# A change to a kernel

A Trainium2 kernel in Tile. Each change is traced through the code before it is run; then its result is given, and at the end why.

## The inputs

From the reference program:

~~~python
D_MODEL = 2048
BATCH = 1
SEQ = 256
DEPTH = 1
N_MIXERS = 2
HEAD_DIM = 128
GDN_QK_HEADS = D_MODEL // HEAD_DIM
GDN_V_HEADS = 2 * GDN_QK_HEADS
GDN_CONV = 4
GDN_CHUNK = 64
GDN_DQK = GDN_QK_HEADS * HEAD_DIM
GDN_DV = GDN_V_HEADS * HEAD_DIM
GDN_CONV_CH = 2 * GDN_DQK + GDN_DV
GDN_IN = GDN_CONV_CH + GDN_DV + 2 * GDN_V_HEADS
NSA_Q_HEADS = D_MODEL // HEAD_DIM
NSA_KV_HEADS = NSA_Q_HEADS // 4
NSA_GROUP = NSA_Q_HEADS // NSA_KV_HEADS
N_BRANCH = 3
CMP_LEN = 32
CMP_STRIDE = 16
SLC_LEN = 64
SLC_TOP = 16
WINDOW = 512
NSA_QBLOCK = 64
NSA_DQ = NSA_Q_HEADS * HEAD_DIM
NSA_DKV = NSA_KV_HEADS * HEAD_DIM
NSA_IN = NSA_DQ + 6 * NSA_DKV + NSA_Q_HEADS * N_BRANCH
_FF_RAW = -(-8 * D_MODEL // 3)
D_FF = -(-_FF_RAW // 256) * 256
ROPE_THETA = 10000.0
POS_OFFSET_MAX = 32768
LN_EPS = 1e-5
NORM_EPS = 1e-6
ALPHA_DN = (2 * DEPTH) ** 0.25
BETA_DN = (8 * DEPTH) ** -0.25
CHUNK = 64
CONV_WIDTH = D_MODEL
CONV_K = 3
SSM_WIDTH = D_MODEL // 2
SSM_GROUP = 16
SSM_STATE = 64
def setup_inputs(seed=0):
    out = dict(first_inputs(seed))
    for name, value in second_inputs(seed + 1).items():
        if name != "x":
            out[name + "_2"] = value
    return out
def setup_inputs(seed=0):
    import zlib
    import numpy as np
    out = dict(_drawn_inputs(seed))
    spreads = {}
    factors = {'mod_b': 4.884,
     'ln_b': 3.617,
     'gdn_norm_w': 3.353,
     'norm_g_2': 5.887,
     'a_re_2': 64.0,
     'a_im_2': 64.0,
     'log_dt_2': 64.0,
     'b_re_2': 64.0,
     'b_im_2': 64.0,
     'c_re_2': 64.0,
     'c_im_2': 64.0,
     'b_glu_2': 200.0,
     'final_g_2': 22.039,
     'd_skip_2': 4.817,
     'w_glu_2': 7.005,
     'w_out_b_2': 4.262}
    for name, (base, spread) in spreads.items():
        noise = np.random.default_rng([zlib.crc32(name.encode()), seed]).standard_normal(out[name].shape)
        drawn = base * np.exp(spread * noise) if base else spread * noise
        out[name] = __import__('jax').numpy.asarray(drawn.astype(out[name].dtype))
    for name, factor in factors.items():
        out[name] = (out[name] * factor).astype(out[name].dtype)
    return out
~~~

## The kernel

This version passes the check below. Parts that the changes do not touch are left out, as marked.

~~~python
import math
from contextlib import ExitStack
import numpy as np
import concourse.bass as bass
import concourse.tile as tile
from concourse import mybir
F32 = mybir.dt.float32
F32R = mybir.dt.float32r
I32 = mybir.dt.int32
AF = mybir.ActivationFunctionType
OP = mybir.AluOpType
T = 256
D = 2048
KD = D // 128
NQK = 16
NV = 32
NG = 8
HG = NV // NG
DFF = 5632
KF = DFF // 128
U = 4
ALPHA = 2.0 ** 0.25
LN_EPS = 1e-5
# ... lines 24 to 30 stand in the diff
    return [("z", 64 + HG * g + i) for i in range(HG)]
# ... lines 32 to 38 stand in the diff
KO = 14
OGB = 8
QKB = 8
BVB = 12
MAB = 4
FG = KF // 2
IN2 = {"v": 0, "bg": 16, "cg": 32, "za": 48, "u": 64, "zb": 72, "ga": 80, "gb": 96}
FFN_KO = [("gu", f + h * KF) for f in range(KO // 2) for h in range(2)]
TWO_KO = [IN2["u"] + i for i in range(8)] + [IN2[n] + f for f in range(2) for n in ("v", "cg", "bg", "za")][:6]
def plan():
    units = []
    def add(blocks):
        for i in range(0, len(blocks), U):
            units.append(blocks[i:i + U])
# ... lines 53 to 59 stand in the diff
    outer("gu", [ft for _, ft in FFN_KO])
    for g in range(2):
        f0 = KO // 2 if g == 0 else FG
        add([("gu", kt, f + h * KF) for f in range(f0, FG * (g + 1)) for h in range(2) for kt in range(KD)])
        add([("gd", kt, ft) for ft in range(KD) for kt in range(FG * g, FG * (g + 1))])
    outer("wi", TWO_KO)
    add([("wi", kt, IN2[n] + f) for f in range(1, 16) for n in ("v", "cg", "bg", "za")
         if IN2[n] + f not in TWO_KO for kt in range(KD)])
    add([b for f in range(8) for b in [("wg", kt, f) for kt in range(8)]
         + [("wi", kt, IN2["zb"] + f) for kt in range(KD)]])
    add([b for f in range(16) for b in [("wi", kt, IN2["ga"] + f) for kt in range(KD)]
         + [("wa", kt, f) for kt in range(16)] + [("wi", kt, IN2["gb"] + f) for kt in range(KD)]
         + [("wb", kt, f) for kt in range(8)]])
    add([("wo", kt, f) for f in range(16) for kt in range(16)])
    return units
def rsqrt(nc, pool, dst, src, n, name):
    i = pool.tile([128, 8], I32, tag="rsi", name=name + "i")[:, :n]
    h = pool.tile([128, 8], F32, tag="rsh", name=name + "h")[:, :n]
    t = pool.tile([128, 8], F32, tag="rst", name=name + "t")[:, :n]
    y = pool.tile([128, 8], F32, tag="rsy", name=name + "y")[:, :n]
    v = nc.vector
    v.tensor_scalar(i, src.bitcast(I32), 1, None, op0=OP.logical_shift_right)
    v.tensor_scalar(y.bitcast(I32), i, -1.0, 1597463007.0, op0=OP.mult, op1=OP.add)
    v.tensor_scalar(h, src, -0.5, None, op0=OP.mult)
    for k in range(3):
        v.tensor_tensor(t, y, y, op=OP.mult)
        v.tensor_tensor(t, t, h, op=OP.mult)
        v.scalar_tensor_tensor(dst if k == 2 else y, t, 1.5, y, op0=OP.add, op1=OP.mult)
# ... lines 88 to 96 left out
    X, N, P, I = view(x), view(n), view(p), view(i)
# ... lines 98 to 107 left out
    v.tensor_scalar(I, I, 23, None, op0=OP.logical_shift_left)
    v.scalar_tensor_tensor(dst, P, 1.0, I.bitcast(F32), op0=OP.add, op1=OP.mult)
# ... lines 110 to 112 left out
    def tile(self, shape, dtype, name=None):
        v = self.t[:shape[0], self.i, :int(np.prod(shape[1:]))]
        self.i += 1
        return v if dtype == F32 else v.bitcast(dtype)
class Timed:
    def __init__(self, eng, name, K):
        self.eng, self.name, self.K = eng, name, K
# ... lines 120 to 131 left out
    def __init__(self, gen, low, t, free=False):
        self.gen, self.low, self.ready, self.free = gen, low, t, free
class Kernel:
# ... lines 135 to 139 left out
        self.slots, self.slot_of, self.nslot = [0.0] * 5, {}, 0
# ... lines 141 to 144 left out
        self.wpool = pool(name="wpool", bufs=1)
        self.big = pool(name="big", bufs=1)
# ... lines 147 to 150 left out
        self.raw, self.hl = {}, {}
# ... lines 152 to 154 left out
        self.m_open = []
        self.nfront = 0
        self.alive = {}
    def load_to(self, n):
        n = min(n, len(self.units))
        while self.loaded < n:
            u = self.loaded
            nb = len(self.units[u])
            r = self.wpool.tile([128, U, 128], F32, tag="raw", name="raw", bufs=self.RAW)
            w = self.A["w"]
            src = bass.AP(tensor=w.tensor, offset=w.offset + int(self.off[u]),
# ... lines 166 to 169 left out
    def split_to(self, n):
        n = min(n, len(self.units))
        while self.split_done < n:
# ... lines 173 to 181 left out
            eng = self.nc.vector if vec <= max(now, self.t["gpsimd"]) + 0.12 + c * 0.0022 else self.nc.gpsimd
# ... lines 183 to 198 left out
    def mm3(self, ps, key, xh, xl, start, stop):
        h, l = self.block(key)
        t = self.nc.tensor
        t.matmul(ps, lhsT=h, rhs=xh, start=start, stop=False, skip_group_check=True)
        t.matmul(ps, lhsT=h, rhs=xl, start=False, stop=False, skip_group_check=True)
        t.matmul(ps, lhsT=l, rhs=xh, start=False, stop=stop, skip_group_check=True)
    def job(self, ps, name, ft, kts, xh, xl, clear=True):
        for i, kt in enumerate(kts):
            self.mm3(ps, (name, kt, ft), xh(kt), xl(kt), clear and i == 0, i == len(kts) - 1)
# ... lines 208 to 212 left out
        after = max([self.there.get(x, 0.0) for x in names[name == "tensor":]])
# ... lines 214 to 238 left out
    def add(self, gen, low=False, free=False):
        self.gens.append(Side(gen, low, self.t["tensor"], free))
    def front(self, gen):
        self.gens.insert(self.nfront, Side(gen, False, self.t["tensor"]))
        self.nfront += 1
# ... lines 244 to 275 left out
    def ahead(self, dst, src, eng=None):
# ... lines 277 to 280 left out
    def get(self, tag, n):
        while self.alive.get(tag, 0) >= n:
            yield None
        self.alive[tag] = self.alive.get(tag, 0) + 1
        rel = self.released.setdefault(tag, [0.0] * n)
        t = rel.pop(0)
        if self.cur and t > self.cur.ready:
            self.at(t)
            yield 1
    def put(self, tag, k=1):
        self.alive[tag] -= k
        self.released[tag] += [self.cur.ready if self.cur else self.t["tensor"]] * k
    def flag(self, key):
        self.flags[key] = self.cur.ready if self.cur else self.t["tensor"]
    def wait(self, *keys):
        while not all(k in self.flags for k in keys):
            yield None
        t = max([self.flags[k] for k in keys], default=0.0)
        if t > self.cur.ready:
            self.at(t)
            yield 1
    def need(self, *keys):
        self.idle(lambda: all(k in self.flags for k in keys), keys)
        self.t["tensor"] = max(self.t["tensor"], *[self.flags[k] for k in keys])
    def ps_m(self, shape=(128, 2, T), name="psm", readers=1):
        if len(self.m_open) >= 3:
            self.idle(lambda: self.m_open[0][0] <= 0, "ps_m")
            self.m_open.pop(0)
        self.m_open.append([readers])
        return self.psum.tile(list(shape), F32, tag="m", name=name, bufs=3)
    def ps_done(self, e):
        if e:
            e[0] -= 1
    def ps_s(self, shape=(128, 512), name="pss"):
        p = self.psum.tile(list(shape), F32, tag="s", name=name, bufs=5)
        self.slot_of = {n: i for n, i in self.slot_of.items() if i != self.nslot % 5}
        self.slot_of[p[:].tensor.name] = self.nslot % 5
        self.nslot += 1
        return p
# ... lines 320 to 322 left out
    def constants(self):
        nc, A, c = self.nc, self.A, self.const
        def get(name, shape, eng=None):
            t = c.tile(shape, F32, name="c_" + name)
            (eng or nc.scalar).dma_start(t[:], A[name])
            return t
        self.cvec = get("cvec", [128, KD])
        self.modb = get("modb", [128, 6, KD])
        self.ident = get("ident", [128, 128])
        self.mask = get("mask", [128, 128])
        nc.vector.tensor_scalar(self.mask[:], self.mask[:], 8192.0, -8192.0, op0=OP.mult, op1=OP.add)
        self.convw = get("convw", [128, 64, 4])
        self.small = get("small", [128, 1])
# ... lines 336 to 339 left out
        self.lng = get("lng", [128, 2, KD])
        self.lnb = get("lnb", [128, 2, KD])
        self.gains = get("gains", [128, 2, KD])
        self.convw2 = get("convw2", [128, 16, 3])
        self.s5d = get("s5d", [128, 8])
        self.bglu = get("bglu", [128, 8])
        nc.vector.tensor_scalar(self.bglu[:], self.bglu[:], 0.5, None, op0=OP.mult)
# ... lines 347 to 352 stand in the diff
        nc.scalar.activation(self.cond[:], self.cvec[:], AF.Silu)
        self.modv = c.tile([128, 6, KD], F32, name="modv")
        nc.vector.tensor_scalar(self.modb[:, 1], self.modb[:, 1], 1.0, None, op0=OP.add)
# ... lines 356 to 358 left out
    def modulate(self, sp):
# ... lines 360 to 362 left out
        def load(i):
            kt, q = divmod(i, 4)
            if kt < KD:
                m = sp.tile([128, 4, 256], F32, tag="mod", name="mod", bufs=9)
                mods[i] = m, self.ahead(m[:], self.A["moda"][kt, :, 4 * q:4 * q + 4])
                if q == 3:
                    xs[kt] = sp.tile([128, T], F32, tag="x", name="x", bufs=3)
# ... lines 370 to 373 left out
        for kt in range(KD):
# ... lines 375 to 392 left out
            x = xs.pop(kt)
            g.tensor_tensor(two[0][:], two[0][:], acc[1][:], op=OP.add)
            yield 1
            ps = self.ps_s((128, 2, 128))
            for s in range(2):
                for i, a in enumerate((acc[0], two[0])):
                    nc.tensor.matmul(ps[:, s], lhsT=a[:, 128 * s:128 * s + 128], rhs=self.ones[:],
                                     start=i == 0, stop=i == 1, skip_group_check=True)
            mv = self.modv
# ... lines 402 to 430 stand in the diff
        self.bv, self.E, self.cols = {}, {}, {}
        self.Mt, self.At, self.kg, self.TT, self.md = {}, {}, {}, {}, {}
        self.bgd = self.dram.tile([NV, T], F32, name="bgd")
        self.bgc = self.const.tile([128, 2, 64], F32, name="bgc")
        self.egl = self.const.tile([128, NV], F32, name="egl")
        self.egc1 = self.const.tile([128, NV], F32, name="egc1")
# ... lines 437 to 454 stand in the diff
        self.add(self.modulate(sp))
        for n, kts in enumerate(START_K):
            self.need(*[("h", kt) for kt in kts])
            if n == len(START_K) - 1:
                exp_exact(nc, sp, self.nal, self.nal, ([128, NV], lambda t: t[:]), "e2")
# ... lines 460 to 462 left out
                self.gp = gctx.enter_context(tc.tile_pool(name="gdn", bufs=1))
                self.add(self.gemv((2, 3, 4, 5)), low=True)
                for g in range(NG):
                    self.add(self.g_decay(g))
# ... lines 467 to 478 stand in the diff
            self.front(self.consumer(kind, ft, ps[:, 0], self.m_open[-1]))
    def hold(self, tag, n):
        for _ in self.get(tag, n):
            assert False, tag
    def consumer(self, kind, ft, ps, ent):
        if kind == "ba":
            return self.gates(ps, ent)
        if kind in "kq":
            return self.conv_qk(ps, ent, ft, kind, ft % 16)
        return self.conv_v(ps, ent, ft) if kind == "v" else self.z_gate(ps, ent, ft - 64)
    def conv_qk(self, ps, ent, ft, kind, i):
        if i not in self.qk:
            self.qk[i] = None
            yield from self.get("qk", QKB)
            self.qk[i] = self.qkp.tile([128, 2, T], F32, tag="qk", name="qk", bufs=QKB)
# ... lines 494 to 510 left out
    def conv_v(self, ps, ent, ft):
# ... lines 512 to 517 left out
        yield from self.wait("gates")
# ... lines 519 to 529 left out
    def z_gate(self, ps, ent, h):
        g, i = divmod(h, HG)
        if i == 0 and g not in self.og:
            yield from self.get("og", OGB)
            self.og[g] = self.ogp.tile([128, HG, T], F32, tag="og", name="og", bufs=OGB)
# ... lines 535 to 544 left out
        raw = scr[0:64, 28:32].rearrange("p a b -> p (a b)")
# ... lines 546 to 572 left out
        v.tensor_tensor(x, x, self.bcast(self.nal, 2, NV), op=OP.mult)
# ... lines 574 to 595 left out
    def g_decay(self, g):
        nc = self.nc
        yield from self.wait("rows", ("kq", g - 1) if g else "rows")
        E = self.gp.tile([128, HG, 2, 128], F32, tag="E", name="E")
        b = self.bgd
        src = bass.AP(tensor=b.tensor, offset=b[:].offset + HG * g * T, ap=[[0, 128], [1, HG * T]])
# ... lines 602 to 614 left out
    def g_kq(self, g):
# ... lines 616 to 618 left out
        yield from self.wait(*[(k, q0 + i) for k in "kq" for i in range(2)])
        yield from self.get("cols", 5)
        yield from self.get("sq", 1)
        sq = self.gp.tile([128, 2, 2, T], F32, tag="sq", name="sq")
# ... lines 623 to 636 left out
        yield from self.wait("gates")
        cl = self.gp.tile([128, 4, HG, 2], F32, tag="cl", name="cl", bufs=5)
        hs = slice(HG * g, HG * g + HG)
        for s in range(2):
            rk = r[:, s, 0, :, None].to_broadcast([128, 2, 2])
# ... lines 642 to 661 left out
        EB = self.gp.tile([128, HG, 2, 128], F32, tag="sq", name="EB")
# ... lines 663 to 665 left out
        yield from self.wait(("E", g))
# ... lines 667 to 671 left out
        for i in range(2):
            qk = self.qk[q0 + i]
# ... lines 674 to 703 left out
    def g_solve(self):
# ... lines 705 to 723 left out
        for g in range(NG):
# ... lines 725 to 729 left out
            yield from self.wait(("kq", g))
# ... lines 731 to 754 left out
    def relayout(self, g):
        yield from self.get("TT", 1)
        TT = self.gp.tile([128, 8, 64], F32, tag="TT", name="TT")
        for b in range(2):
            src = bass.AP(tensor=self.xd.tensor, offset=self.xd[:].offset + b * 4096,
# ... lines 760 to 764 left out
    def g_chain(self, g):
# ... lines 766 to 768 left out
        yield from self.wait(("solve", g), ("chain", g - 1) if g else ("solve", g), *[("v", h) for h in hs])
# ... lines 770 to 778 left out
        for s in range(2):
            rr = [self.bv[h][:, s] for h in hs]
# ... lines 781 to 832 left out
        sq = gp.tile([128, 2, HG, 128], F32, tag="sq", name="osq")
# ... lines 834 to 838 left out
        f = gp.tile([128, 2, HG], F32, tag="of", name="of")
# ... lines 840 to 853 left out
        yield from self.wait(*[("z", h) for h in hs])
        og = self.og[g]
# ... lines 856 to 866 left out
    def gemv(self, vecs, chunk=256, kb=2):
# ... lines 868 to 880 left out
        for i, (vec, c, k) in enumerate(jobs):
# ... lines 882 to 898 left out
            p = self.ps_s((128, n, 128))
            for j in range(n):
                nc.tensor.matmul(p[:, j], lhsT=acc[:, j * 128:(j + 1) * 128], rhs=self.ones[:],
                                 start=True, stop=True)
            w = slice(n * c, n * c + n)
            v.tensor_tensor(self.modv[:, vec, w], p[:, :, 0], self.modb[:, vec, w], op=OP.add)
            if c == D // chunk - 1:
                self.flag(("mod", vec))
    def gdn_out(self):
        nc = self.nc
# ... lines 909 to 926 stand in the diff
            nc.sync.dma_start(t[:], self.A["xt"][:, 4 * q:4 * q + 4])
            yield 1
            yield 1
            v.tensor_scalar(t[:], t[:], ALPHA, None, op0=OP.mult)
            self.flag(("x", q))
# ... lines 932 to 1019 stand in the diff
    def ffn(self):
# ... lines 1021 to 1037 stand in the diff
            ah = fp.tile([128, FG, T], F32R, name="ah")
            al = fp.tile([128, FG, T], F32R, name="al")
            def act(f, ps, ent):
                yield from self.get("sg", 3)
                sg = fp.tile([128, T], F32, tag="sg", name="sg", bufs=3)
# ... lines 1043 to 1045 left out
                yield 1
                nc.scalar.activation(ah[:, f % FG], sg[:], AF.Copy)
                v.tensor_tensor(al[:, f % FG], sg[:], ah[:, f % FG].bitcast(F32), op=OP.subtract)
# ... lines 1049 to 1059 stand in the diff
            for g in range(2):
# ... lines 1061 to 1076 stand in the diff
        v, g = nc.vector, nc.gpsimd
        sc = Scratch(self.ogp.tile([128, 4, T], F32, tag="og", name="ang", bufs=OGB), 0)
        col = lambda name: pool.tile([128, 32], F32, tag="s5" + name, name="s5" + name)
# ... lines 1080 to 1086 left out
        are, aim = prm[:, 0], prm[:, 1]
# ... lines 1088 to 1173 left out
    def s5_scan(self, pool):
# ... lines 1175 to 1181 left out
        for part in range(2):
            t = pool.tile([128, 4, T], F32, tag="tab", name="btf", bufs=4)
            tf = t[:].rearrange("p a b -> p (a b)")
            nc.sync.dma_start(tf, self.s5bt[part].rearrange("p f c -> p (f c)"))
            hf = bth[:, part].rearrange("p f c -> p (f c)")
# ... lines 1187 to 1189 left out
        self.tab, self.py = {}, {}
# ... lines 1191 to 1193 left out
                t = pool.tile([128, 4, T], F32, tag="tab", name="tab", bufs=4)
# ... lines 1195 to 1198 left out
        for f in range(8):
            yield from self.wait(("u", f), *([("y", f - 1)] if f > 1 else []))
            if f + 1 < 8:
                yield from self.wait(*([("y", f - 1)] if f else []))
                table(f + 1)
            for r in range(4):
                self.add(self.s5_tile(pool, f, r))
                yield from self.wait(("s5", 4 * f + r - 1) if f or r else ("u", f))
    def s5_tile(self, pool, f, r):
# ... lines 1208 to 1213 left out
        for part in range(2):
            h, l = self.bth[rows, part, f], self.btl[rows, part, f]
            for i, (w, x) in enumerate(((h, self.uh), (h, self.ul), (l, self.uh))):
                nc.tensor.matmul(p[:, part], lhsT=w, rhs=x[rows, f], start=i == 0 and part == 0, stop=i == 2,
                                 skip_group_check=True)
# ... lines 1219 to 1247 left out
        u = self.uf[:, f]
# ... lines 1249 to 1251 left out
        nc.scalar.activation(t1, u, AF.Square)
        v.tensor_scalar(t1, t1, 0.044715, 1.0, op0=OP.mult, op1=OP.add)
        tt(v, t1, t1, u, OP.mult)
        nc.scalar.activation(t2, t1, AF.Tanh, scale=math.sqrt(2 / math.pi))
        v.scalar_tensor_tensor(u, t2, 1.0, u, op0=OP.add, op1=OP.mult)
        self.put("sx")
        self.flag(("y", f))
        yield 1
# ... lines 1260 to 1297 stand in the diff
            nc.scalar.activation(p[:], ps[:, 0], AF.Copy)
            v.tensor_tensor(p[:], p[:], ps[:, 1], op=OP.mult)
            ent[0] = 0
            yield 1
            acc = self.ya[f // 4][:, f % 4]
            nc.scalar.activation(acc, p[:], AF.Copy, scale=self.convw2[:, f, 2:3])
# ... lines 1304 to 1306 left out
            self.put("pc")
            self.flag(("cv", f))
            yield 1
        def conv_gate(f, ps, ent):
            yield from self.wait(("cv", f))
            yield from self.get("sz", 2)
            sz = sp.tile([128, T], F32, tag="sz", name="sz", bufs=2)
# ... lines 1314 to 1318 left out
            nc.gpsimd.tensor_tensor(acc, acc, sz[:], op=OP.mult)
            self.put("sz")
            self.flag(("ya", f))
# ... lines 1322 to 1335 stand in the diff
                    continue
                ps = self.ps_m()
                for h in range(2):
                    self.job(ps[:, h], "wi", IN2[names[h]] + f, range(KD), hk, lk)
                self.front((conv_in if w == 0 else conv_gate)(f, ps, self.m_open[-1]))
        self.need(*[("y", f) for f in range(8)])
        ybh = sp.tile([128, 8, T], F32R, tag="bth", name="ybh")
        ybl = sp.tile([128, 8, T], F32R, tag="btl", name="ybl")
        for q in range(2):
            w = slice(4 * q, 4 * q + 4)
            nc.scalar.activation(ybh[:, w], self.uf[:, w], AF.Copy, scale=0.5)
            v.scalar_tensor_tensor(ybl[:, w], self.uf[:, w], 0.5, ybh[:, w].bitcast(F32),
                                   op0=OP.mult, op1=OP.subtract)
        y2h = tp.tile([128, 8, T], F32R, tag="uh", name="y2h")
        y2l = tp.tile([128, 8, T], F32R, tag="ul", name="y2l")
        def glu(f, ps, ent):
            t = sp.tile([128, 2, T], F32, tag="glu", name="glu", bufs=2)
# ... lines 1353 to 1371 left out
        with tc.tile_pool(name="last", bufs=1) as lp:
# ... lines 1373 to 1381 left out
            def gated(f, w, ps, ent):
# ... lines 1383 to 1393 left out
                nc.scalar.activation(mh[:, f], t[:], AF.Copy, scale=0.5)
                v.scalar_tensor_tensor(ml[:, f], t[:], 0.5, mh[:, f].bitcast(F32), op0=OP.mult, op1=OP.subtract)
                self.put("gt", 2)
                self.flag(("m", f))
                yield 1
            for f in range(16):
                ps = self.ps_m()
                self.job(ps[:, 0], "wi", IN2["ga"] + f, range(KD), hk, lk)
                self.job(ps[:, 1], "wa", f, range(16), lambda k: yah[:, k], lambda k: yal[:, k])
                self.front(gated(f, 0, ps, self.m_open[-1]))
                ps = self.ps_m()
                self.job(ps[:, 0], "wi", IN2["gb"] + f, range(KD), hk, lk)
                self.job(ps[:, 1], "wb", f, range(8), lambda k: y2h[:, k], lambda k: y2l[:, k])
# ... lines 1407 to 1430 stand in the diff
    with ExitStack() as ctx:
        ctx.enter_context(tc.manual_schedule())
        K = Kernel(ctx, tc, A, stop, dbg)
        K.gvp = ctx.enter_context(tc.tile_pool(name="gvp", bufs=1))
        K.cpool = ctx.enter_context(tc.tile_pool(name="cpool", bufs=2))
        K.ogp = ctx.enter_context(tc.tile_pool(name="ogp", bufs=1))
        K.constants()
        K.gdn()
        if stop == "gdn":
            K.drain()
            for g in range(NG):
# ... lines 1442 to 1456 left out
def blocks_of(inp):
    src = {n: np.asarray(inp[k])[0] for n, k in
# ... lines 1459 to 1466 left out
        for i, (name, kt, ft) in enumerate(u):
# ... lines 1468 to 1527 left out
~~~

## The check

Each version is built for the chip and then run in the instruction-level simulator with its race detector on. The run must end, and the outputs must be finite and agree with the reference within bounds. A version can fail by a data race, a semaphore race, a deadlock, NaN or inf, wrong values, a read of memory that it has not written, or a refusal by the build. The simulator fills memory that was never written with NaN and refuses most reads of bytes that still belong to an earlier tile. Tile gives a tile its slot at its first write; tiles of one tag take their slots in the order in which the code first writes them, while other ready work may be reordered; a deadlock over slots is found when the kernel is built. The race detector takes semaphore waits and drains, with what follows from them, as order. Queue order serves between TensorE's matmuls and transposes, except in the row-tile case below; on another engine it does not order a compute instruction's write after an earlier compute instruction's read, whatever the distance. It also counts as data races, when nothing orders them, two engines on one PSUM bank and 32-partition quadrant, reads included; two matmuls from different row tiles of one tiling mode into one bank and quadrant; and two Pool instructions in which different Q7 cores both read or both write the same 16 partitions, the cores being counted from each operand's start partition. A wait on an engine's compute instruction covers its earlier compute instructions. Most reads of SBUF or PSUM bytes last written under another tensor's name are refused, padding included.

## Change 1, to the kernel above

~~~diff
--- before.py
+++ after.py
@@ -24,7 +24,7 @@
 NORM_EPS = 1e-6
 MAGIC = 12582912.0
 def kq_tiles(g):
-    return [("k", 16 + 2 * g + i) for i in range(2)] + [("q", 2 * g + i) for i in range(2)]
+    return [t for i in range(2) for t in (("k", 16 + 2 * g + i), ("q", 2 * g + i))]
 def v_tiles(g):
     return [("v", 32 + HG * g + i) for i in range(HG)]
 def z_tiles(g):
@@ -32,7 +32,8 @@
 LEAD = 3
 ZLEAD = 7
 START_K = ((0, 1), (2, 3), (4, 5, 6, 7), (8, 9, 10, 11), (12, 13, 14, 15))
-START = [("ba", 96)] + [t for g in range(LEAD) for t in kq_tiles(g)] + [t for g in range(ZLEAD) for t in z_tiles(g)]
+START = [t for g in range(LEAD) for t in kq_tiles(g)] + [t for g in range(ZLEAD) for t in z_tiles(g)]
+START = [[("ba", 96)]] + [START[i:i + 2] for i in range(0, len(START), 2)]
 REST = []
 for _g in range(NG):
     REST += (kq_tiles(_g) if _g >= LEAD else []) + v_tiles(_g) + (z_tiles(_g) if _g >= ZLEAD else [])
@@ -53,7 +54,7 @@
     def outer(name, fts):
         for kt in range(KD):
             add([(name, kt, ft) for ft in fts])
-    add([("gi", kt, ft) for kts in START_K for _, ft in START for kt in kts])
+    add([("gi", kt, ft) for kts in START_K for tiles in START for _, ft in tiles for kt in kts])
     add([("gi", kt, ft) for _, ft in REST for kt in range(KD)])
     for a in (0, 16):
         add([("go", kt, ft) for ft in range(KD) for kt in range(a, a + 16)])
@@ -347,6 +348,7 @@
         self.s5r = c.tile([128, 32], F32, name="s5r")
         self.s5tab = self.dram.tile([8, 2, 128, 4, T], F32, name="s5tab")
         self.s5bt = self.dram.tile([2, 128, 8, 128], F32, name="s5bt")
+        self.sums = c.tile([128, 4], F32, name="sums")
         self.ones = c.tile([128, 128], F32, name="ones")
         nc.vector.memset(self.ones[:], 1.0)
         self.cond = c.tile([128, KD], F32, name="cond")
@@ -402,29 +404,26 @@
             for s in (1, 0):
                 v.tensor_tensor(mv[:, s, kt:kt + 1], ps[:, 1 - s, 0:1], self.modb[:, s, kt:kt + 1], op=OP.add)
             sc, sh = mv[:, 1, kt:kt + 1], mv[:, 0, kt:kt + 1]
-            nc.scalar.activation(self.hh[:, kt], x[:], AF.Identity, bias=sh, scale=sc)
+            nc.scalar.activation(self.hk(kt), x[:], AF.Identity, bias=sh, scale=sc)
             hf = sp.tile([128, T], F32, tag="hf", name="hf", bufs=2)
             v.tensor_scalar(hf[:], x[:], sc, sh, op0=OP.mult, op1=OP.add)
-            v.tensor_tensor(self.hl_[:, kt], hf[:], self.hh[:, kt].bitcast(F32), op=OP.subtract)
+            v.tensor_tensor(self.lk(kt), hf[:], self.hk(kt).bitcast(F32), op=OP.subtract)
             self.flag(("h", kt))
             yield 1
-    def gather(self, i, ps, ent, first, last):
-        kind, ft = START[i]
-        dst = self.place[i]
+    def gather(self, tiles, dst, ps, ent, first, last):
         if first:
             self.nc.scalar.activation(dst, ps, AF.Copy)
         else:
             self.nc.vector.tensor_tensor(dst, ps, dst, op=OP.add)
         self.ps_done(ent)
         if last:
-            yield 1
-            yield from self.consumer(kind, ft, dst, None)
+            for i, (kind, ft) in enumerate(tiles):
+                self.front(self.consumer(kind, ft, dst[:, i], None))
+            yield 1
     def gdn(self):
         nc, tc = self.nc, self.tc
-        self.hh = self.big.tile([128, KD, T], F32R, tag="acth", name="hh")
-        self.hl_ = self.big.tile([128, KD, T], F32R, tag="actl", name="hl")
-        hk = lambda k: self.hh[:, k]
-        lk = lambda k: self.hl_[:, k]
+        self.acts("x")
+        hk, lk = self.hk, self.lk
         gctx = self.gctx = ExitStack()
         self.qkp = gctx.enter_context(tc.tile_pool(name="qkp", bufs=1))
         self.og, self.qk, self.place = {}, {}, []
@@ -437,18 +436,18 @@
         for g in list(range(ZLEAD)) + [NG - 1]:
             self.hold("og", OGB)
             self.og[g] = self.ogp.tile([128, HG, T], F32, tag="og", name="og", bufs=OGB)
-        for kind, ft in START:
+        for tiles in START:
+            kind, ft = tiles[0]
             if kind == "ba":
-                self.place.append(self.og[NG - 1][:, 0])
+                self.place.append(self.og[NG - 1][:, 0:1])
             elif kind == "z":
                 g, i = divmod(ft - 64, HG)
-                self.place.append(self.og[g][:, i])
+                self.place.append(self.og[g][:, i:i + 2])
             else:
                 i = ft % 16
-                if i not in self.qk:
-                    self.hold("qk", QKB)
-                    self.qk[i] = self.qkp.tile([128, 2, T], F32, tag="qk", name="qk", bufs=QKB)
-                self.place.append(self.qk[i][:, 0 if kind == "k" else 1])
+                self.hold("qk", QKB)
+                self.qk[i] = self.qkp.tile([128, 2, T], F32, tag="qk", name="qk", bufs=QKB)
+                self.place.append(self.qk[i][:])
         start = tc.tile_pool(name="start", bufs=1)
         sp = start.__enter__()
         self.load_to(2)
@@ -467,12 +466,12 @@
                     self.add(self.g_kq(g))
                     self.add(self.g_chain(g))
                 self.add(self.g_solve(), free=True)
-            for i, (kind, ft) in enumerate(START):
-                if i % 2 == 0:
-                    ps = self.ps_m(readers=min(2, len(START) - i))
-                ent = self.m_open[-1]
-                self.job(ps[:, i % 2], "gi", ft, kts, hk, lk, i % 2 == 0)
-                self.front(self.gather(i, ps[:, i % 2], ent, n == 0, n == len(START_K) - 1))
+            for tiles, dst in zip(START, self.place):
+                ps = self.ps_m()
+                for i, (kind, ft) in enumerate(tiles):
+                    self.job(ps[:, i], "gi", ft, kts, hk, lk, i == 0)
+                self.front(self.gather(tiles, dst, ps[:, :len(tiles)], self.m_open[-1], n == 0,
+                                       n == len(START_K) - 1))
         for kind, ft in REST:
             ps = self.ps_m()
             self.job(ps[:, 0], "gi", ft, range(KD), hk, lk)
@@ -909,18 +908,19 @@
         v = nc.vector
         self.r = [None] * 4
         self.need(("mod", 2))
-        def split(g, h, l, k):
-            nc.scalar.activation(h[:, k:k + 4], self.og[g][:], AF.Copy)
-            v.tensor_tensor(l[:, k:k + 4], self.og[g][:], h[:, k:k + 4].bitcast(F32), op=OP.subtract)
+        def split(g, h, l):
+            nc.scalar.activation(h[:], self.og[g][:], AF.Copy)
+            v.tensor_tensor(l[:], self.og[g][:], h[:].bitcast(F32), op=OP.subtract)
             self.put("og")
             del self.og[g]
-        def evict(f, ps, ent):
-            r = self.r[f // 4]
-            v.scalar_tensor_tensor(r[:, f % 4], ps, self.modv[:, 2, f:f + 1], r[:, f % 4],
-                                   op0=OP.mult, op1=OP.add)
+        def evict(half, f, ps, ent):
+            r = self.rk(f)
+            v.scalar_tensor_tensor(r, ps, self.modv[:, 2, f:f + 1], r, op0=OP.mult, op1=OP.add)
             self.ps_done(ent)
-            self.flag(("r", f))
-            yield 1
+            self.flag(("r", half, f))
+            yield 1
+            if half:
+                yield from self.centred(pp, 0, f)
         def fetch(q):
             yield from self.get("og", OGB)
             t = self.r[q] = self.ogp.tile([128, 4, T], F32, tag="og", name="r", bufs=OGB)
@@ -932,88 +932,120 @@
             yield 1
         for half in range(2):
             if half == 0:
-                h = self.big.tile([128, KD, T], F32R, tag="acth", name="oh")
-                l = self.big.tile([128, KD, T], F32R, tag="actl", name="ol")
+                self.acts("o")
+                h, l = self.hq, self.lq
             else:
                 self.need(("chain", NG - 1))
                 self.gctx.close()
                 post = self.tc.tile_pool(name="post", bufs=1)
                 pp = post.__enter__()
-                h = pp.tile([128, KD, T], F32R, name="oh2")
-                l = pp.tile([128, KD, T], F32R, name="ol2")
+                h = [pp.tile([128, 4, T], F32R, name="oh%d" % q) for q in range(4)]
+                l = [pp.tile([128, 4, T], F32R, name="ol%d" % q) for q in range(4)]
+                self.front(self.centre(pp, 0, [("r", 1, f) for f in range(8)]))
             for g in range(4):
                 self.need(("chain", 4 * half + g))
-                split(4 * half + g, h, l, 4 * g)
+                split(4 * half + g, h[g], l[g])
             if half == 0:
                 for q in range(4):
                     self.add(fetch(q))
             for f in range(KD):
                 ps = self.ps_m()
                 self.job(ps[:, 0], "go", f, range(16 * half, 16 * half + 16),
-                         lambda k: h[:, k % 16], lambda k: l[:, k % 16])
+                         lambda k: h[k % 16 // 4][:, k % 4], lambda k: l[k % 16 // 4][:, k % 4])
                 if half == 0:
                     self.need(("x", f // 4))
-                self.front(evict(f, ps[:, 0], self.m_open[-1]))
+                self.front(evict(half, f, ps[:, 0], self.m_open[-1]))
         self.need(("mod", 3), ("mod", 4))
         self.drain()
         post.__exit__(None, None, None)
     def bcast(self, t, n, width):
         return t[:, None, :].to_broadcast([128, n, width])
-    def norm_cols(self, pool, sq, eps, scale):
+    def acts(self, name):
+        self.hq, self.lq = [[self.big.tile([128, 4, T], F32R, tag="act%s%d" % (p, q), name=name + p)
+                             for q in range(4)] for p in "hl"]
+    def hk(self, k):
+        return self.hq[k // 4][:, k % 4]
+    def lk(self, k):
+        return self.lq[k // 4][:, k % 4]
+    def rk(self, k):
+        return self.r[k // 4][:, k % 4]
+    def centre(self, pool, which, keys):
+        yield from self.wait(*keys)
         nc = self.nc
-        p = self.ps_s((128, 2))
-        for q in range(4):
-            s4 = sq(q)
-            for i in range(4):
-                for s in range(2):
-                    nc.tensor.matmul(p[:, s:s + 1], lhsT=s4[:, i, s * 128:(s + 1) * 128],
-                                     rhs=self.ones[:, 0:1], start=q == 0 and i == 0 and s == 0,
-                                     stop=q == 3 and i == 3, skip_group_check=True)
-        c = pool.tile([128, 2], F32, tag="ncol", name="ncol")
-        r = pool.tile([128, 2], F32, tag="nrs", name="nrs")
-        nc.vector.tensor_scalar(c[:], p[:], 1.0 / D, eps, op0=OP.mult, op1=OP.add)
-        rsqrt(nc, self.cpool, r[:], c[:], 2, "rn")
-        b = self.ps_s((128, 2, 128))
-        for s in range(2):
-            nc.tensor.transpose(b[:, s], r[:, s:s + 1].to_broadcast([128, 128]), self.ident[:])
+        nc.vector.memset(self.sums[:], 0.0)
+        p = self.ps_s((128, T))
+        for k in range(8):
+            nc.tensor.matmul(p[:], lhsT=self.ones[:], rhs=self.rk(k), start=k == 0, stop=k == 7)
+        self.mid = pool.tile([128, T], F32, tag="mid", name="mid")
+        nc.scalar.activation(self.mid[:], p[:], AF.Copy, scale=2.0 / D)
+        self.flag(("mid", which))
+        yield 1
+        for q, eng in enumerate((nc.vector, nc.gpsimd)):
+            eng.tensor_tensor(self.r[q][:], self.r[q][:], self.bcast(self.mid, 4, T), op=OP.subtract)
+        yield 1
+        for k in range(8):
+            yield from self.tile_sums(pool, which, k)
+    def centred(self, pool, which, k):
+        if k < 8:
+            return
+        yield from self.wait(("mid", which))
+        self.nc.vector.tensor_tensor(self.rk(k), self.rk(k), self.mid[:], op=OP.subtract)
+        yield from self.tile_sums(pool, which, k)
+    def tile_sums(self, pool, which, k, mean=True):
+        nc = self.nc
+        yield from self.get("sqt", 2)
+        sq = pool.tile([128, T], F32, tag="sqt", name="sqt", bufs=2)
+        nc.scalar.activation(sq[:], self.rk(k), AF.Square)
+        yield 1
+        p = self.ps_s((128, 4))
+        for i in range(0 if mean else 2, 4):
+            src = (self.rk(k), sq[:])[i // 2]
+            nc.tensor.matmul(p[:, i:i + 1], lhsT=src[:, i % 2 * 128:i % 2 * 128 + 128], rhs=self.ones[:, 0:1],
+                             start=i == (0 if mean else 2), stop=i == 3, skip_group_check=True)
+        self.put("sqt")
+        w = slice(0 if mean else 2, 4)
+        nc.vector.tensor_tensor(self.sums[:, w], self.sums[:, w], p[:, w], op=OP.add)
+        self.flag(("sum", which, k))
+        yield 1
+    def scales(self, which, eps, dst=None):
+        nc = self.nc
+        v = nc.vector
+        n = 4 if which < 2 else 2
+        if which < 3:
+            self.need(*[("sum", which, k) for k in range(KD)])
+        c = self.cpool.tile([128, 4], F32, tag="ncol", name="ncol")
+        r = self.cpool.tile([128, 4], F32, tag="nrs", name="nrs")
+        v.tensor_scalar(c[:, 2:4], self.sums[:, 2:4], 1.0 / D, eps, op0=OP.mult, op1=OP.add)
+        if n == 4:
+            v.tensor_scalar(c[:, 0:2], self.sums[:, 0:2], 1.0 / D, None, op0=OP.mult)
+            v.tensor_tensor(r[:, 2:4], c[:, 0:2], c[:, 0:2], op=OP.mult)
+            v.tensor_tensor(c[:, 2:4], c[:, 2:4], r[:, 2:4], op=OP.subtract)
+        rsqrt(nc, self.cpool, r[:, 0:2], c[:, 2:4], 2, "rn")
+        if n == 4:
+            v.tensor_tensor(r[:, 2:4], c[:, 0:2], r[:, 0:2], op=OP.mult)
+        b = self.ps_s((128, 2, T)) if dst is None else dst
+        for i in range(n):
+            nc.tensor.transpose(b[:, i // 2, i % 2 * 128:i % 2 * 128 + 128],
+                                r[:, i:i + 1].to_broadcast([128, 128]), self.ident[:])
         return b
-    def center(self, pool):
-        nc = self.nc
-        p = self.ps_s((128, T))
-        for k in range(KD):
-            nc.tensor.matmul(p[:], lhsT=self.ones[:], rhs=self.r[k // 4][:, k % 4],
-                             start=k == 0, stop=k == KD - 1)
-        mu = pool.tile([128, T], F32, tag="mu", name="mu")
-        nc.scalar.activation(mu[:], p[:], AF.Copy, scale=1.0 / D)
-        for q in range(4):
-            eng = nc.gpsimd if q == 3 else nc.vector
-            eng.tensor_tensor(self.r[q][:], self.r[q][:], self.bcast(mu, 4, T), op=OP.subtract)
-    def squares(self, pool, bufs=2):
-        def sq(q):
-            s4 = pool.tile([128, 4, T], F32, tag="sq4", name="sq4", bufs=bufs)
-            self.nc.scalar.activation(s4[:], self.r[q][:], AF.Square)
-            return s4
-        return sq
-    def layer_norm(self, pool, which):
-        nc = self.nc
-        self.center(pool)
-        b = self.norm_cols(pool, self.squares(pool), LN_EPS, None)
-        b = b[:].rearrange("p s t -> p (s t)")
-        for q in range(4):
-            nc.vector.tensor_tensor(self.r[q][:], self.r[q][:], self.bcast(b, 4, T), op=OP.mult)
-    def affine(self, k, which):
-        r = self.r[k // 4][:, k % 4]
-        self.nc.vector.tensor_scalar(r, r, self.lng[:, which, k:k + 1], self.lnb[:, which, k:k + 1],
-                                     op0=OP.mult, op1=OP.add)
-    def outer(self, name, fts, prep):
+    def normalize(self, k, which, b):
+        r = self.rk(k)
+        self.nc.vector.tensor_tensor(r, r, b[:, 0], op=OP.mult)
+        self.nc.vector.tensor_tensor(r, r, b[:, 1], op=OP.subtract)
+        self.nc.scalar.activation(r, r, AF.Identity, scale=self.lng[:, which, k:k + 1],
+                                  bias=self.lnb[:, which, k:k + 1])
+    def outer(self, name, fts, prep, hooks={}):
         ko = [self.ps_m(readers=2) for _ in range(3)] + [self.ps_s((128, 2, T)) for _ in range(4)]
         prep(0)
         prep(1)
         for kt in range(KD):
-            if kt + 2 < KD:
-                prep(kt + 2)
+            for k in (2 * kt + 2, 2 * kt + 3):
+                if k < KD:
+                    prep(k)
+            if kt in hooks:
+                hooks[kt]()
             for i in range(KO):
-                self.mm3(ko[i // 2][:, i % 2], (name, kt, fts[i]), self.hh[:, kt], self.hl_[:, kt],
+                self.mm3(ko[i // 2][:, i % 2], (name, kt, fts[i]), self.hk(kt), self.lk(kt),
                          kt == 0 and i % 2 == 0, kt == KD - 1)
         ent = self.m_open[-3:] + [[2] for _ in range(4)]
         return list(zip(ko, ent))
@@ -1021,17 +1053,16 @@
         nc, tc = self.nc, self.tc
         v = nc.vector
         with tc.tile_pool(name="ffn", bufs=1) as fp:
-            self.hh = self.big.tile([128, KD, T], F32R, tag="acth", name="h2h")
-            self.hl_ = self.big.tile([128, KD, T], F32R, tag="actl", name="h2l")
-            self.layer_norm(fp, 0)
+            self.acts("f")
+            planes = self.scales(0, LN_EPS)
             def prep(k):
-                self.affine(k, 0)
-                r = self.r[k // 4][:, k % 4]
+                self.normalize(k, 0, planes)
+                r = self.rk(k)
                 s, b = self.modv[:, 4, k:k + 1], self.modv[:, 3, k:k + 1]
-                nc.scalar.activation(self.hh[:, k], r, AF.Identity, bias=b, scale=s)
+                nc.scalar.activation(self.hk(k), r, AF.Identity, bias=b, scale=s)
                 hf = fp.tile([128, T], F32, tag="hf", name="hf", bufs=2)
                 v.tensor_scalar(hf[:], r, s, b, op0=OP.mult, op1=OP.add)
-                v.tensor_tensor(self.hl_[:, k], hf[:], self.hh[:, k].bitcast(F32), op=OP.subtract)
+                v.tensor_tensor(self.lk(k), hf[:], self.hk(k).bitcast(F32), op=OP.subtract)
             first = self.outer("gu", [ft for _, ft in FFN_KO], prep)
             for q in range(4):
                 v.tensor_scalar(self.r[q][:], self.r[q][:], ALPHA, None, op0=OP.mult)
@@ -1049,11 +1080,14 @@
                 self.put("sg")
                 self.flag(("act", f))
                 yield 1
-            def down(f, ps, ent):
-                r = self.r[f // 4][:, f % 4]
+            def down(half, f, ps, ent):
+                r = self.rk(f)
                 v.scalar_tensor_tensor(r, ps, self.modv[:, 5, f:f + 1], r, op0=OP.mult, op1=OP.add)
                 self.ps_done(ent)
+                self.flag(("d", half, f))
                 yield 1
+                if half:
+                    yield from self.centred(fp, 1, f)
             for f, (ps, ent) in enumerate(first):
                 self.front(act(f, ps, ent))
             self.add(self.s5_setup(fp))
@@ -1061,16 +1095,17 @@
                 for f in range(KO // 2 if g == 0 else FG, FG * (g + 1)):
                     ps = self.ps_m()
                     for h in range(2):
-                        self.job(ps[:, h], "gu", f + h * KF, range(KD), lambda k: self.hh[:, k],
-                                 lambda k: self.hl_[:, k])
+                        self.job(ps[:, h], "gu", f + h * KF, range(KD), self.hk, self.lk)
                     self.front(act(f, ps, self.m_open[-1]))
                 self.need(*[("act", f) for f in range(FG * g, FG * (g + 1))])
                 self.need(("mod", 5))
+                if g:
+                    self.front(self.centre(fp, 1, [("d", 1, f) for f in range(8)]))
                 for f in range(KD):
                     ps = self.ps_m()
                     self.job(ps[:, 0], "gd", f, range(FG * g, FG * (g + 1)), lambda k: ah[:, k - FG * g],
                              lambda k: al[:, k - FG * g])
-                    self.front(down(f, ps[:, 0], self.m_open[-1]))
+                    self.front(down(g, f, ps[:, 0], self.m_open[-1]))
             self.drain()
     def s5_setup(self, pool):
         nc = self.nc
@@ -1260,38 +1295,72 @@
     def second(self, out):
         nc, tc = self.nc, self.tc
         v = nc.vector
-        self.hh = self.big.tile([128, KD, T], F32R, tag="acth", name="h3h")
-        self.hl_ = self.big.tile([128, KD, T], F32R, tag="actl", name="h3l")
+        self.acts("s")
         tp_ = tc.tile_pool(name="two", bufs=1)
         tp = tp_.__enter__()
-        with tc.tile_pool(name="norm2", bufs=1) as npool:
-            self.layer_norm(npool, 1)
-            for k in range(KD):
-                self.affine(k, 1)
-            b = self.norm_cols(npool, self.squares(npool), NORM_EPS, None)
-            rr = npool.tile([128, T], F32, name="rr")
-            nc.scalar.activation(rr[:], b[:].rearrange("p s t -> p (s t)"), AF.Copy)
-            def prep(k):
-                t = npool.tile([128, T], F32, tag="hf", name="hf", bufs=3)
-                v.tensor_tensor(t[:], self.r[k // 4][:, k % 4], rr[:], op=OP.mult)
-                s = self.gains[:, 0, k:k + 1]
-                nc.scalar.activation(self.hh[:, k], t[:], AF.Copy, scale=s)
-                v.scalar_tensor_tensor(self.hl_[:, k], t[:], s, self.hh[:, k].bitcast(F32),
-                                       op0=OP.mult, op1=OP.subtract)
-            first = self.outer("wi", TWO_KO, prep)
         self.uh = tp.tile([128, 8, T], F32R, tag="uh", name="uh")
         self.ul = tp.tile([128, 8, T], F32R, tag="ul", name="ul")
         sp_ = tc.tile_pool(name="s5", bufs=1)
         sp = sp_.__enter__()
         self.uf = sp.tile([128, 8, T], F32, name="uf")
+        rr = tp.tile([128, T], F32, name="rr")
+        planes = self.scales(1, LN_EPS)
+        def operand(k, t):
+            s = self.gains[:, 0, k:k + 1]
+            nc.scalar.activation(self.hk(k), t, AF.Copy, scale=s)
+            v.scalar_tensor_tensor(self.lk(k), t, s, self.hk(k).bitcast(F32), op0=OP.mult, op1=OP.subtract)
+        def prep(k):
+            self.normalize(k, 1, planes)
+            operand(k, self.rk(k))
+        hold = {}
+        def square(q):
+            def run():
+                if q == 0:
+                    hold["p"] = self.ps_s((128, 2, T))
+                p = hold["p"]
+                s4 = sp.tile([128, 4, T], F32, tag="tab", name="sq4", bufs=4)
+                nc.scalar.activation(s4[:], self.r[q][:], AF.Square)
+                for i in range(4):
+                    for s in range(2):
+                        nc.tensor.matmul(p[:, 0, s:s + 1], lhsT=s4[:, i, s * 128:(s + 1) * 128],
+                                         rhs=self.ones[:, 0:1], start=q == 0 and i == 0 and s == 0,
+                                         stop=q == 3 and i == 3, skip_group_check=True)
+            return run
+        def factors():
+            p = hold["p"]
+            v.tensor_copy(self.sums[:, 2:4], p[:, 0, 0:2])
+            self.scales(3, NORM_EPS, p[:])
+            nc.scalar.activation(rr[:], p[:, 0], AF.Copy)
+        def rebuild(q):
+            def run():
+                for k in range(4 * q, 4 * q + 4):
+                    t = sp.tile([128, T], F32, tag="cp", name="hf", bufs=2)
+                    v.tensor_tensor(t[:], self.rk(k), rr[:], op=OP.mult)
+                    operand(k, t[:])
+            return run
+        hooks = {8 + q: square(q) for q in range(4)}
+        hooks[12] = factors
+        hooks.update({13 + q: rebuild(q) for q in range(3)})
+        first = self.outer("wi", TWO_KO, prep, hooks)
+        rebuild(3)()
         self.ya = [self.ogp.tile([128, 4, T], F32, tag="og", name="ya", bufs=OGB) for _ in range(4)]
         def take_u(f, ps, ent):
-            nc.scalar.activation(self.uh[:, f], ps, AF.Copy)
-            v.tensor_copy(self.uf[:, f], ps)
-            self.ps_done(ent)
-            v.tensor_tensor(self.ul[:, f], self.uf[:, f], self.uh[:, f].bitcast(F32), op=OP.subtract)
+            w = slice(f, f + 2)
+            v.tensor_tensor(self.uf[:, w], ps, self.bcast(rr, 2, T), op=OP.mult)
+            ent[0] = 0
+            nc.scalar.activation(self.uh[:, w], self.uf[:, w], AF.Copy)
+            v.tensor_tensor(self.ul[:, w], self.uf[:, w], self.uh[:, w].bitcast(F32), op=OP.subtract)
             self.flag(("u", f))
-            yield 1
+            self.flag(("u", f + 1))
+            yield 1
+        def scaled(gen, f, ps, ent):
+            yield from self.get("scl", 2)
+            t = sp.tile([128, 2, T], F32, tag="glu", name="scl", bufs=2)
+            v.tensor_tensor(t[:], ps, self.bcast(rr, 2, T), op=OP.mult)
+            ent[0] = 0
+            yield 1
+            yield from gen(f, t, [0])
+            self.put("scl")
         def conv_in(f, ps, ent):
             yield from self.get("pc", 2)
             p = sp.tile([128, T], F32, tag="cp", name="cp", bufs=2)
@@ -1322,14 +1391,12 @@
             yield 1
         for i, (ps, ent) in enumerate(first):
             if i < 4:
-                for h in range(2):
-                    self.front(take_u(2 * i + h, ps[:, h], ent))
+                self.front(take_u(2 * i, ps[:], ent))
             else:
                 f, w = divmod(i - 4, 2)
-                self.front((conv_in if w == 0 else conv_gate)(f, ps, ent))
+                self.front(scaled(conv_in if w == 0 else conv_gate, f, ps[:], ent))
         self.add(self.s5_scan(sp))
-        hk = lambda k: self.hh[:, k]
-        lk = lambda k: self.hl_[:, k]
+        hk, lk = self.hk, self.lk
         for f in range(1, 16):
             for w, names in enumerate((("v", "cg"), ("bg", "za"))):
                 if IN2[names[0]] + f in TWO_KO:
@@ -1407,24 +1474,29 @@
                 self.front(gated(f, 1, ps, self.m_open[-1]))
             self.need(*[("m", f) for f in range(16)])
             self.drain()
+            v.memset(self.sums[:], 0.0)
             def last(f, ps, ent):
-                r = self.r[f // 4][:, f % 4]
+                r = self.rk(f)
                 v.tensor_tensor(r, ps, r, op=OP.add)
                 self.ps_done(ent)
-                yield 1
+                yield from self.tile_sums(lp, 2, f, mean=False)
+                nc.scalar.activation(r, r, AF.Copy, scale=self.gains[:, 1, f:f + 1])
             for f in range(16):
                 ps = self.ps_m()
                 self.job(ps[:, 0], "wo", f, range(16), lambda k: mh[:, k], lambda k: ml[:, k])
                 self.front(last(f, ps[:, 0], self.m_open[-1]))
             self.drain()
-            b = self.norm_cols(lp, self.squares(lp, 1), NORM_EPS, None)
-            b = b[:].rearrange("p s t -> p (s t)")
+            b = self.scales(2, NORM_EPS)
+            rr = lp.tile([128, T], F32, name="rl")
+            nc.scalar.activation(rr[:], b[:, 0], AF.Copy)
             for q in range(4):
                 r = self.r[q]
-                v.tensor_tensor(r[:], r[:], self.bcast(b, 4, T), op=OP.mult)
-                for i in range(4):
-                    nc.scalar.activation(r[:, i], r[:, i], AF.Copy, scale=self.gains[:, 1, 4 * q + i:4 * q + i + 1])
-                nc.sync.dma_start(out[:, 4 * q:4 * q + 4], r[:])
+                if q == 1:
+                    nc.gpsimd.tensor_tensor(r[:], r[:], self.bcast(rr, 4, T), op=OP.mult)
+                else:
+                    v.tensor_tensor(r[:], r[:], self.bcast(b[:, 0], 4, T), op=OP.mult)
+            for q in (0, 2, 1, 3):
+                nc.sync.dma_start(out[:, 4 * q:4 * q + 4], self.r[q][:])
         tp_.__exit__(None, None, None)
 def emit(tc, A, out, stop=None, dbg=None):
     nc = tc.nc
~~~

### Trace

1. The hunks, in order.
- `kq_tiles` and `START`: k and q of one head become a pair, and `START` becomes a list of groups. `plan()` walks the groups.
- New constant `sums` [128,4].
- `modulate` writes through `hk`/`lk`. `gather` takes a whole `ps_m` tile.
- `acts`: eight tiles [128,4,T] under tags `acth0..3` and `actl0..3` replace `acth`/`actl`.
- `gdn_out`: `split` works per quarter, `evict` calls `centred`, and `centre` is fronted.
- New `centre`, `centred`, `tile_sums`, `scales`, `normalize`: PSUM tag "s" (bufs=5), SBUF tags "mid" and "sqt".
- `outer`: two preps per trip, plus hooks.
- `ffn`: `planes = self.scales(0, ...)` before `outer`. `down` calls `centred`.
- `second`: hooks `square`, `factors`, `rebuild`; new `take_u` and `scaled`; tags "tab", "cp", "glu".
- Tail: `tile_sums(mean=False)`, `rl`, one GpSimd multiply, reordered output DMAs.

2. START. The flat list holds 3·4 + 7·4 = 40 tiles, so 20 pairs plus the "ba" group. Pair 0 is ("k",16),("q",0), and both give `ft % 16` = 0. The destination `self.qk[i][:]` has k in plane 0 and q in plane 1, the same planes as the removed `0 if kind == "k" else 1`. Six "qk" holds stand against QKB = 8. The z pairs start at i = 0 or 2. `plan()` and the job loop both run kts, then tiles, then kt, so the weight order agrees.

3. Gather bank. `ps_m` is (128,2,T) fp32 = 2048 bytes per partition, one bank. Only i == 0 gets `clear`. Job 1 finds its bits cleared and overwrites columns 256..511. One instruction reads both planes after both jobs are emitted, and `ps_done` takes `readers=1` to 0.

4. `centre` arithmetic. p sums 8 tiles × 128 partitions = 1024 features, and `2.0 / D` = 1/1024, so `mid` is a per-token shift. `centre` shifts r[0] and r[1], which are tiles 0..7. `centred` returns for k < 8 and shifts 8..15. `scales` forms the mean, E[x²]+eps−mean², its rsqrt and mean·rstd, and `normalize` computes r·b0 − b1. A layer norm does not change under a per-token shift, so the values agree. The memset of `sums` precedes `self.flag(("mid", which))`, and every `tile_sums` for which 0 or 1 follows that flag.

5. `tile_sums`. Four one-column matmuls go to a fresh "s" tile, `start` on the first only, with disjoint columns. The add reads p with no yield after `ps_s`, so the slot is short-lived. With `mean=False` only columns 2:4 are written and read. "sqt" has `get("sqt", 2)` against bufs=2.

6. Do the "s" slots suffice in `ffn`? `planes` takes one slot and `ko` takes four, which makes 5 of bufs=5. The last reader of `planes` is `prep(15)`. Trip kt preps 2kt+2 and 2kt+3: trip 0 does 2 and 3, trip 3 does 8 and 9, trip 6 does 14 and 15, and trip 7 does none. `prep(k)` always comes before trip k. No further "s" tile stands in the printed lines of `ffn` and `outer` before `act`, so their own count holds at five.

7. The same count in `second`. `hold["p"]` is a sixth tile, asked for at kt = 8. The four `ko` tiles stay live to kt = 15, so it needs the slot of `planes`. That slot's last read is `normalize(15, 1, planes)` at trip 6, and nothing it needs lies after trip 8. The slot frees without a cycle. `scales(3, ..., p[:])` is given `dst` and allocates nothing. With n = 2 it skips `need`.

8. The bank of `hold["p"]`. Matmuls write `p[:, 0, 0]` and `p[:, 0, 1]` over trips 8..11, with `start` only at q=0, i=0, s=0. The `mm3` starts happen at kt == 0 and in other banks, so the bits survive. `factors` copies `p[:, 0, 0:2]`. The two transposes then write columns 0:128 and 128:256 of plane 0. They read r, which derives from `sums[:, 2:4]` and so from the copy, which orders the overwrite after the read. ScalarE then reads `p[:, 0]`, fully written, and plane 1 is never read.

9. Does `rebuild` overwrite operands still in use? In `outer` the hook runs before the matmuls of its trip. `rebuild(0)` at kt=13 rewrites tiles 0..3, `rebuild(1)` at 14 rewrites 4..7, and `rebuild(2)` at 15 rewrites 8..11, all consumed by earlier trips. Trips 13..15 read hq[3], which `rebuild(3)()` rewrites only after `outer` returns. All 14 `ko` results are therefore unscaled, and `take_u` and `scaled` multiply them by `rr` along the token axis. Later jobs use the scaled operand. The two paths agree.

10. Tags in `sp`. "sq4" takes the four "tab" slots, each released after its eight matmuls. "cp" is used by `rebuild` before any `conv_in`. `scaled` is called three times (i = 4, 5, 6) against `get("scl", 2)`. The first is `conv_in(0)`, which sets ("cv",0) without waiting on the others. The second is `conv_gate(0)`, which waits on that flag. The third gets its slot after the first `put`. "scl" [128,2,T] matches the size of "glu". `conv_in` reads `ps[:, 0]` and `ps[:, 1]`, now in SBUF, and the throwaway `[0]` takes `ent[0] = 0`.

11. Space. Removed with `norm2`: mu 1 + sq4 8 + hf 3 + rr 1 = 13 KiB. `two` (16 KiB, plus rr 1) and `s5` now open before `outer`, but they stood together later in any case. `two` and `s5` together grow by about 1 KiB for `rr`. `post` gains mid and sqt, 3 KiB, after `gctx.close()`. `ffn` trades 9 KiB for 3. `last` trades 4 KiB for 3. The full total cannot be formed from the printed lines.

12. Operand legality. Each new VectorE instruction has at most one PSUM input, as in `tensor_tensor(r, r, b[:, 0])`. The GpSimd instructions read `mid` and `rr`, both in SBUF, from partition 0. In the tail ScalarE reads `b[:, 0]` and VectorE then reads the same bank. The Trainium skill, "PSUM — Partial Sum Buffer", counts two readers on one bank and quadrant as a collision. Both access one tile, and Tile serializes two engines on one bank within a tensor. `manual_schedule` is a method of `tc`, and its body is not shown.

13. Tail. `v.memset(self.sums[:], 0.0)` follows `self.drain()`. In `last`, the Square of r is emitted before the in-place gain, so the sums use ungained values. The in-place write after a read on one tile is a dependency Tile tracks. The result is r·gain·rstd, as before. `drain` sets all ("sum",2,k) flags before `scales(2)`.

14. Cross-pool `mid`. It is reassigned in `centre(fp, 1, ...)` before ("mid",1) is flagged, so `centred` never reads the tile of the closed `post` pool. `self.drain()` precedes both pool exits.

15. Weighing. No fault follows from the printed lines. The riskiest new access is the sixth "s" tile in `second`, closed by `for k in (2 * kt + 2, 2 * kt + 3)`, which ends the reads of `planes` at trip 6. Next come the two-engine read of `b` in the tail and the SBUF peak, which cannot be totalled. The forecast is a pass.

Verdict before the run: it passes the check (chance of passing: 66 in 100).

### Result

The version passed the check.

## Why change 1 passed

A near version deadlocked:

~~~text
DeadlockException: Deadlock detected!
Tile raw_14365 (needed by I-14366, InstDMACopy from kernel.py::124) is waiting for a slot of tag 'raw' (without tag= or offset=, a tile's tag is its name) of pool 'wpool' (bufs=6); all of that tag's slots are held by raw_13908, raw_13926, raw_13944, raw_14311, raw_14329, raw_14347.
Tile oh2_14295 (needed by I-14304, InstActivation from kernel.py::124) is waiting for a slot of tag 'oh2' (without tag= or offset=, a tile's tag is its name) of pool 'post' (bufs=1); all of that tag's slots are held by oh2_14294.
If the tiles on a line above must be live at the same time, raise bufs= for their tag or give some of them another tag.
[cut]
~~~

From that version to this one:

~~~diff
--- before.py
+++ after.py
@@ -940,6 +940,6 @@
                 post = self.tc.tile_pool(name="post", bufs=1)
                 pp = post.__enter__()
-                h = [pp.tile([128, 4, T], F32R, name="oh2") for _ in range(4)]
-                l = [pp.tile([128, 4, T], F32R, name="ol2") for _ in range(4)]
+                h = [pp.tile([128, 4, T], F32R, name="oh%d" % q) for q in range(4)]
+                l = [pp.tile([128, 4, T], F32R, name="ol%d" % q) for q in range(4)]
                 self.front(self.centre(pp, 0, [("r", 1, f) for f in range(8)]))
             for g in range(4):
~~~

The place that the near version broke is the second half of `gdn_out`, where one [128,KD,T] operand became four quarter tiles. The code fixes their lifetime: `for g in range(4)` runs `split` on all four before any job, and every "go" job reads k = 16..31 through `h[k % 16 // 4][:, k % 4]`, so each job needs all four `h` and all four `l` tiles. They must be live together.

The rule comes from the message: without `tag=` or `offset=`, a tile's tag is its name, and pool `post` has bufs=1. The line `name="oh%d" % q` gives four tags with one slot each, and `"ol%d" % q` does the same for `l`.

The near version named all four "oh2". There oh2_14294 held the single slot and oh2_14295 waited for it at I-14304, an activation, likely the Copy in `split`. The first tile is released only after the last job, while the first job already needs the second tile: a cycle. The wait of raw_14365 is likely a consequence, the weight stream standing behind the stalled activation. The kernel before the change used `name="oh2"` safely because it made one tile under that name. For the first half, `acts` sets `tag="act%s%d" % (p, q)`. The near version's deadlock, found while building, gives no program.

On a chip. No chip run of this version is shown, and a pass in the simulator leaves that open.

The trace in hindsight. The forecast was right, but two steps hold false details that did not affect it. Step 7 ties the skipped `need` to n = 2, while the test is `if which < 3` (`scales(2, ...)` also has n = 2 and does call `need`), and it says that `scales(3, ...)` allocates nothing, while it takes "ncol", "nrs" and the `rsqrt` tiles from `cpool` and only takes no "s" tile. Step 11 says that `two` now opens before `outer`, but that pool was already entered before `norm2`; only its tiles `uh` and `ul` and the pool `s5` moved ahead. Steps 6 and 7 carried it: `planes` plus four `ko` tiles fill bufs=5, and `prep(15)` at trip 6 frees the slot that `hold["p"]` needs at kt = 8. The trace never tested the names of the four `oh`/`ol` tiles in `post`, the lines the near version broke; step 1 noted only "`split` works per quarter". The result settles the SBUF total of step 11 and, in the simulator, the two-engine read of `b` in step 12. Steps 12, 13 and 14 rested on bodies that are not shown (`manual_schedule`, a method of `tc`, and the left-out `drain`), step 10 on the left-out rest of `conv_in`.

To carry over. When one tile is split into a list of tiles that a later job reads together, check that each has its own tag (the name, where no `tag=` or `offset=` is given) or that `bufs` covers the whole list.
